# A change to a kernel

A Trainium2 kernel in raw Bass. Each change is traced through the code before it is run; then its result is given, and at the end why.

## The inputs

From the reference program:

~~~python
D_MODEL = 1024
BATCH = 1
SEQ = 512
DEPTH = 2
PLE_DIM = 256
N_EVEN = (DEPTH + 1) // 2
N_ODD = DEPTH // 2
A_WIDTH = D_MODEL // 2
A_GROUPS = 4
A_GROUP_DIM = A_WIDTH // A_GROUPS
A_CHUNK = 128
B_HEADS = 4
B_HEAD_DIM = (D_MODEL // 2) // B_HEADS
B_WIDTH = B_HEADS * B_HEAD_DIM
B_CONV = 4
B_CHUNK = 64
C_HEADS = 8
C_HEAD_DIM = D_MODEL // (2 * C_HEADS)
C_VALUE_DIM = 2 * C_HEAD_DIM
Q_BLOCK = 128
D_FF = 4 * D_MODEL
EVEN_IN = 2 * A_WIDTH + 4 * B_WIDTH + 2 * B_HEADS
NORM_EPS = 1e-6
RES_SCALE = 0.5
CHUNK = 64
CONV_DIM = D_MODEL // 2
CONV_WIDTH = 3
HG_HEADS = 4
HG_DK = 128
HG_DV = (D_MODEL // 2) // HG_HEADS
HG_FDIM = HG_HEADS * HG_DK
HG_WIDTH = HG_HEADS * HG_DV
SB_HEADS = 16
SB_HEAD_DIM = D_MODEL // SB_HEADS
SB_WIDTH = SB_HEADS * SB_HEAD_DIM
D_FF_2 = 4 * D_MODEL
N_EVEN_2 = (DEPTH + 1) // 2
N_ODD_2 = DEPTH // 2
AB_IN = 3 * CONV_DIM + 2 * HG_FDIM + 2 * HG_WIDTH
AB_MIX = CONV_DIM + HG_WIDTH
EPS = 1e-6
_drawn_inputs = setup_inputs
def setup_inputs(seed=0):
    out = dict(first_inputs(seed))
    for name, value in second_inputs(seed + 1).items():
        if name != "x":
            out[name + "_2"] = value
    return out
def setup_inputs(seed=0):
    import zlib
    import numpy as np
    out = dict(_drawn_inputs(seed))
    spreads = {}
    factors = {'gmlp_v_gain': 3.249,
     'attn_q_gain': 2.854,
     'attn_k_gain': 3.046,
     'ln_ple': 4.688,
     'norm_mix_2': 6.713,
     'norm_mlp_2': 46.01,
     'hg_norm_2': 200.0,
     'lb_logits_2': 8.0,
     'q_norm_2': 200.0,
     'k_norm_2': 200.0,
     'w_qkv_2': 8.0,
     'w_out_c_2': 8.0}
    for name, (base, spread) in spreads.items():
        noise = np.random.default_rng([zlib.crc32(name.encode()), seed]).standard_normal(out[name].shape)
        drawn = base * np.exp(spread * noise) if base else spread * noise
        out[name] = __import__('jax').numpy.asarray(drawn.astype(out[name].dtype))
    for name, factor in factors.items():
        out[name] = (out[name] * factor).astype(out[name].dtype)
    return out
~~~

## The kernel

This version passes the check below. Parts that the changes do not touch are left out, as marked.

~~~python
import math
from contextlib import ExitStack
import concourse.bass as bass
from concourse import mybir
F32 = mybir.dt.float32
F32R = mybir.dt.float32r
I32 = mybir.dt.int32
U32 = mybir.dt.uint32
ALU = mybir.AluOpType
ACT = mybir.ActivationFunctionType
AX_X = mybir.AxisListType.X
P = 128
T = 512
NT = T // P
# ... lines 15 to 24 left out
        self.sem, self.names, self.n = sem, list(names), 0
# ... lines 26 to 49 left out
def program(nc: bass.Bass, dram, out, upto="end"):
    rows, col, n_tables = vector_rows()
    ctx = ExitStack()
    with ctx:
        def sb(name, shape, dt=F32):
            return ctx.enter_context(nc.sbuf_tensor(name, shape, dt))
        def sem(name):
            return ctx.enter_context(nc.semaphore(name))
# ... lines 58 to 68 left out
        ident = sb("ident", [P, P])
# ... lines 70 to 72 left out
        upper_s = sb("upper_s", [P, P])
        lower_s = sb("lower_s", [P, P])
        ident_r = sb("ident_r", [P, P], F32R)
        barred = sb("barred", [P, P], F32R)
# ... lines 77 to 87 left out
        pair = [ctx.enter_context(nc.psum_tensor(f"pair{i}", [P, 2, T], F32)) for i in range(3)]
# ... lines 89 to 154 left out
        def take(shape):
            n = int(math.prod(shape))
            a = arena[:, arena_at[0]:arena_at[0] + n]
            arena_at[0] += n
            assert arena_at[0] <= scratch_size, arena_at
            if len(shape) == 2:
                a = a.rearrange("p (a b) -> p a b", b=shape[1])
            if len(shape) == 3:
                a = a.rearrange("p (a b c) -> p a b c", b=shape[1], c=shape[2])
            return a
# ... lines 165 to 361 left out
        def setup_scalar(act):
            setup_loads(act)
            for n in range(8):
                act.wait_ge(x_turned, n + 1)
                nc.scalar.activation(h[:, n, :], ps[2 + n % 2][:, :], ACT.Copy).then_inc(x_copied, 1)
            act.wait_ge(small_load, n_small)
            nc.scalar.activation(neg_exp_a, gates_b[:, 0:4], ACT.Exp).then_inc(acted, 1)
            act.wait_ge(for_act, 1)
            nc.scalar.activation(small[:, 40:42], small[:, 38:40], ACT.Exp).then_inc(acted, 1)
            act.wait_ge(for_act, 2)
            nc.scalar.activation(small[:, 56:68], small[:, 44:56], ACT.Exp).then_inc(acted, 1)
# ... lines 373 to 413 left out
        def ada_finish(v, layer):
            v.wait_ge(ada_turned, 6 * layer + 8)
            at = 48 * layer
            nc.vector.tensor_tensor(mod[:, at:at + 48], ps[6][:, 0:48], vt[:, col["ada_b_2"] + at:col["ada_b_2"] + at + 48],
                                    ALU.add).then_inc(mod_ready, 1)
# ... lines 419 to 423 left out
        def setup_vector(v):
# ... lines 425 to 458 left out
            for i in range(2):
                link(nc.vector.tensor_tensor(lam_in[:, 2 * i, :], lam_in[:, 2 * i, :], lam_in[:, 2 * i + 1, :], ALU.mult))
                link(nc.vector.tensor_reduce(small[:, 38 + i:39 + i], lam_in[:, 2 * i, :], AX_X, ALU.add))
# ... lines 462 to 470 left out
            link(nc.vector.tensor_scalar(lam, small[:, 40:41], small[:, 41:42], LAM_INIT, ALU.subtract, ALU.add))
            link(nc.vector.tensor_scalar(neg_lam, lam, -1.0, None, ALU.mult))
            link(nc.vector.tensor_tensor(small[:, 68:72], small[:, 56:60], small[:, 60:64], ALU.add))
            link(nc.vector.tensor_tensor(small[:, 68:72], small[:, 68:72], small[:, 64:68], ALU.add))
            link(nc.vector.reciprocal(small[:, 72:76], small[:, 68:72]))
            link(nc.vector.tensor_tensor(lb, small[:, 56:60], small[:, 72:76], ALU.mult))
            link(nc.vector.tensor_scalar(one_minus_lb, lb, -1.0, 1.0, ALU.mult, ALU.add))
# ... lines 478 to 489 left out
        X, M = (x_hi, x_lo), (m_hi, m_lo)
# ... lines 491 to 514 left out
        def norm_add(v, i, k):
# ... lines 516 to 518 left out
            nc.vector.tensor_tensor(rb[:, 1, :], rb[:, 1, :], squares(k), ALU.add).then_inc(*norm_dve(f"acc{k}"))
# ... lines 520 to 542 left out
        def norm_root(act, i):
# ... lines 544 to 547 left out
            nc.scalar.activation(rs[:, :], rb[:, 1, :], ACT.Exp, scale=-0.5).then_inc(*norm_act("rstd"))
# ... lines 549 to 561 left out
        def full_low(v, i, k, tiles):
            f = FULL.index(i)
            v.wait_ge(*full_act.at(f, f"hi{k}"))
            nc.vector.scalar_tensor_tensor(out=x_lo[:, k, :], in0=tiles[:, k % 3, :], scalar=norm_gain(i, k)[1],
                                           in1=x_hi[:, k, :].bitcast(F32), op0=ALU.add,
# ... lines 567 to 582 left out
        def gate_col(block2_layer, half, n):
            if block2_layer is None:
                return 1.0
            c = 48 * block2_layer + 24 * half + 16 + n
            return mod[:, c:c + 1]
        def add_chunk(v, q, j, n, gate, wide=False):
            v.wait_ge(*done(q, j))
            bank = ps[j] if wide else ps[j % 2]
            nc.vector.scalar_tensor_tensor(out=h[:, n, :], in0=bank[:, :], scalar=gate, in1=h[:, n, :],
                                           op0=ALU.mult, op1=ALU.add).then_inc(bank_free[j], 1)
        OUTS = ["out_e", "out_o", "out_ab", "out_c"]
        out_done, out_added = sem("out_done"), sem("out_added")
        def out_count(name, half, n):
            return 4 * (2 * OUTS.index(name) + half) + n // 2 + 1
        def in_bank_0(name, half):
            return half == 0 and name in ("out_o", "out_c")
        def half_bank(name, half, n):
            return ps[0] if in_bank_0(name, half) else ps[n % 2]
        def half_part(pe, name, half, n, places, mixed=None):
            q, j = quads[name] + half, n // 2
            bank = half_bank(name, half, n)
            hi, lo = M
            for k in places:
                if k == 0:
                    pe.wait_ge(*ready(q, j))
                if k == 0 and in_bank_0(name, half):
                    pe.wait_ge(*(half_added(name, half, n - 1) if n else freed(q - 1, 3)))
                elif k == 0:
# ... lines 611 to 613 left out
                    if half and n == 0:
                        pe.wait_ge(out_added, out_count(name, 0, 6))
                    if n >= 2 and n % 2 == 0:
                        pe.wait_ge(out_added, out_count(name, half, n - 2))
                    if n >= 2 and n % 2:
                        pe.wait_ge(*freed(q, j - 1))
                if mixed is not None:
                    pe.wait_ge(*mixed(4 * half + k))
                at, x = 2 * k + n % 2, 4 * half + k
# ... lines 623 to 627 left out
        def half_done(name, half, n):
            return done(quads[name] + half, n // 2) if n % 2 else (out_done, out_count(name, half, n))
        def half_added(name, half, n):
            return freed(quads[name] + half, n // 2) if n % 2 else (out_added, out_count(name, half, n))
        def add_half(v, name, half, n, gate):
            v.wait_ge(*half_done(name, half, n))
            nc.vector.scalar_tensor_tensor(out=h[:, n, :], in0=half_bank(name, half, n)[:, :], scalar=gate,
                                           in1=h[:, n, :], op0=ALU.mult, op1=ALU.add
# ... lines 636 to 682 left out
        def mlp_scalar(act, i, norm_before, next_norm):
            mid_hi, _ = mlp_tiles(i)[1]
            if norm_before in RAW_INTO:
                norm_root(act, norm_before)
            for u, q, quarter in mlp_quarters(act, i):
# ... lines 688 to 693 left out
                for n in range(8):
# ... lines 695 to 699 left out
                    nc.scalar.activation(mid_hi[:, n, :], tt[:, n % 3, :], ACT.Copy).then_inc(*mlp_act(f"hi{n}"))
# ... lines 701 to 753 left out
        ple_pe = Steps(sem("ple_pe"), ["p0", "p1"] + [f"proj{n}" for n in range(8)])
        ple_act = Steps(sem("ple_act"), ["p0", "p1"])
        ple_dve = Steps(sem("ple_dve"), [f"mul{n}" for n in range(8)] + ["add"])
# ... lines 757 to 759 left out
        def ple_tensor(pe, i, norm_before):
            q = quads[f"ple{i}"]
            def turned_p():
                pe.wait_ge(ple_load, 32 * i + 32)
                pe.wait_ge(*freed(q - 1, 3))
                for k in range(2):
                    for b in range(NT):
                        last = nc.tensor.transpose(ps[3 + k][:, b * P:(b + 1) * P], p_in[:, b, k * P:(k + 1) * P], ident[:, :])
                    last.then_inc(*ple_pe(f"p{k}"))
                norm_tensor(pe, norm_before)
            for n in range(8):
# ... lines 771 to 774 left out
                if n < 2:
                    pe.wait_ge(*ple_act.at(i, "p1"))
# ... lines 777 to 782 left out
        def ple_scalar(act, i, norm_before, next_norm):
            for k in range(2):
                act.wait_ge(*ple_pe.at(i, f"p{k}"))
                nc.scalar.activation(p_t[:, k, :], ps[3 + k][:, :], ACT.Copy).then_inc(*ple_act(f"p{k}"))
# ... lines 787 to 798 left out
        def ple_vector(v, i, norm_before, next_norm):
# ... lines 800 to 808 left out
            for n in range(8):
# ... lines 810 to 818 left out
                nc.vector.tensor_tensor(h[:, n, :], h[:, n, :], tt[:, n % 3, :], ALU.add).then_inc(ple_add, 1)
# ... lines 820 to 825 left out
        ple_dve.names.remove("add")
        ple_add = sem("ple_add")
        def rsqrt(act, steps, unit, name, src, dst, tmp, scale):
            nc.scalar.activation(tmp, src, ACT.Ln, scale=scale, bias=eps_col).then_inc(*steps(f"{name}_ln"))
            act.wait_ge(*steps.at(unit, f"{name}_ln"))
            nc.scalar.activation(dst, tmp, ACT.Exp, scale=-0.5).then_inc(*steps(f"{name}_rs"))
# ... lines 832 to 841 left out
        def gmlp_tensor(pe):
# ... lines 843 to 851 left out
            for g in range(4):
# ... lines 853 to 860 left out
                for b in range(NT):
                    last = nc.tensor.transpose(ps[4][:, b * P:(b + 1) * P], gm_xc[:, b * P:(b + 1) * P], ident[:, :])
# ... lines 863 to 870 left out
        def gmlp_scalar(act):
# ... lines 872 to 880 left out
            for g in range(4):
# ... lines 882 to 886 left out
                nc.scalar.activation(gm_nat.rearrange("p b t -> p (b t)"), ps[4][:, :], ACT.Copy).then_inc(*gmlp_act("nat"))
# ... lines 888 to 890 left out
                nc.scalar.activation(m_hi[:, g, :], tt[:, 0, :], ACT.Copy).then_inc(*gmlp_act("hi"))
        def gmlp_vector(v):
            for g in range(4):
# ... lines 894 to 896 left out
                nc.vector.scalar_tensor_tensor(out=gm_xc, in0=ps[2][:, :], scalar=-1.0 / P, in1=gm_v, op0=ALU.mult,
                                               op1=ALU.add).then_inc(*gmlp_dve("xc"))
# ... lines 899 to 903 left out
                nc.vector.scalar_tensor_tensor(out=blocks(gm_s), in0=blocks(ps[5][:, :]), scalar=vt[:, c:c + 1],
                                               in1=over_blocks(gmlp_bs[:, g, :]), op0=ALU.mult,
                                               op1=ALU.add).then_inc(*gmlp_dve("s"))
# ... lines 907 to 920 left out
        def gates_turn(pe):
            pe.wait_ge(*gates_act.at(0, "raw"))
            for b in range(NT):
                last = nc.tensor.transpose(ps[5][:, b * 8:b * 8 + 8], ga_raw[0:8, b * P:(b + 1) * P], ident[0:8, 0:8])
# ... lines 925 to 929 left out
        def gates_scalar(act):
            act.wait_ge(*gates_pe.at(0, "logits"))
            nc.scalar.activation(ga_raw[0:8, :], ps[6][0:8, :], ACT.Copy).then_inc(*gates_act("raw"))
# ... lines 933 to 939 left out
            nc.scalar.activation(ga_e, ga_e, ACT.Exp, scale=-1.0).then_inc(*gates_act("exp"))
            act.wait_ge(*gates_act.at(0, "exp"))
            nc.scalar.activation(ga_e, ga_e, ACT.Ln, bias=1.0).then_inc(*gates_act("ln"))
        def gates_first(v):
            v.wait_ge(*gates_pe.at(0, "turn"))
            logits = ps[5][:, 0:32].rearrange("p (b e) -> p b e", e=8)
            nc.vector.tensor_tensor(ga_x, logits[:, :, 4:8], gates_b[:, 4:8].unsqueeze(1).to_broadcast([P, NT, 4]),
                                    ALU.add).then_inc(*gates_dve("x"))
            nc.vector.tensor_copy(small[:, 37:38], ones[:, 0:1]).then_inc(*gates_dve("copy"))
        def gates_rest(v):
            v.wait_ge(*gates_act.at(0, "ln"))
            nc.vector.scalar_tensor_tensor(out=ga_x, in0=ga_x, scalar=0.0, in1=ga_e, op0=ALU.max,
                                           op1=ALU.add).then_inc(*gates_dve("sp"))
            v.wait_ge(*gates_dve.at(0, "sp"))
            nc.vector.tensor_tensor(g_nat[:, :, :], ga_x, neg_exp_a.unsqueeze(1).to_broadcast([P, NT, 4]),
# ... lines 955 to 982 left out
        delta_act = Steps(sem("delta_act"), ["kb", "kd", "vb"]
# ... lines 984 to 996 left out
        def delta_tensor(pe):
# ... lines 998 to 1027 left out
            for u in range(4):
# ... lines 1029 to 1040 left out
                def turned(bank, src, step):
                    for b in range(NT):
                        s = slice(b * P, (b + 1) * P)
                        last = nc.tensor.transpose(ps[bank][:, s], src[:, s], ident[:, :])
# ... lines 1045 to 1101 left out
        def delta_scalar(act):
            def decays_first(u):
                act.wait_ge(*dfront_pe.at(u, "rows_g"))
                nc.scalar.activation(dl_eg, ps[2][:, :], ACT.Exp).then_inc(*dfront_act("eg"))
                act.wait_ge(*dfront_dve.at(u, "gc_col"))
                nc.scalar.activation(egcol, gccol, ACT.Exp).then_inc(*dfront_act("egc"))
            def decays_rest(u):
                act.wait_ge(*dfront_dve.at(u, "dt_arg"))
                nc.scalar.activation(dl_dt, dl_dt, ACT.Exp).then_inc(*dfront_act("dt"))
                act.wait_ge(*dfront_dve.at(u, "kd_arg"))
                nc.scalar.activation(kdcol, kdcol, ACT.Exp).then_inc(*dfront_act("kd_col"))
# ... lines 1113 to 1126 left out
            def z_raw(u):
                act.wait_ge(*done(quads["delta"] + u, 3))
                nc.scalar.activation(dl_z, ps[1][:, :], ACT.Copy).then_inc(bank_free[3], 1)
# ... lines 1130 to 1132 left out
            def o_high(u):
                act.wait_ge(*delta_out_dve.at(u, "o_g"))
                nc.scalar.activation(m_hi[:, 4 + u, :], tt[:, 0, :], ACT.Copy).then_inc(*delta_out_act("o_hi"))
# ... lines 1136 to 1146 left out
            for u in range(4):
                def scaled(dst, src, cols, step):
                    for b in range(NT):
                        s = slice(b * P, (b + 1) * P)
                        last = nc.scalar.activation(dst[:, s], src[:, s], ACT.Copy, scale=cols[:, b:b + 1])
                    last.then_inc(*delta_act(step))
                def taken(dst, bank, step, n=T):
                    act.wait_ge(*delta_pe.at(u, {"y": "turn"}.get(step[0], step[0]) + step[1:]))
                    nc.scalar.activation(dst, ps[bank][:, 0:n], ACT.Copy).then_inc(*delta_act(step))
                act.wait_ge(*delta_pe.at(u, "k_turn"))
                act.wait_ge(*dfront_dve.at(u, "be"))
                scaled(dl_kb, ps[6], becol, "kb")
# ... lines 1159 to 1196 left out
                nc.scalar.activation(dl_o, ps[2][:, :], ACT.Copy).then_inc(*delta_out_act("o_raw"))
# ... lines 1198 to 1201 left out
        def delta_vector(v):
# ... lines 1203 to 1206 left out
            def conv(u, i, steps=range(4)):
                x, buf = (("q", dl_q), ("k", dl_k), ("v", dl_v))[i]
                src = ps[i % 2]
                for n in steps:
# ... lines 1211 to 1215 left out
                    else:
                        v.wait_ge(*dconv_dve.at(u, f"{x}_tap{n - 1}"))
                        ins = nc.vector.scalar_tensor_tensor(out=buf[:, n:T], in0=src[:, 0:T - n], scalar=t,
                                                             in1=buf[:, n:T], op0=ALU.mult, op1=ALU.add)
# ... lines 1220 to 1225 left out
            def columns(u):
# ... lines 1227 to 1234 left out
                for b in range(NT):
                    last = nc.vector.tensor_scalar(dl_bdiag[:, b, :], ident[:, :], bcol[:, b:b + 1], -1.0, ALU.mult, ALU.mult)
# ... lines 1237 to 1284 left out
            for u in range(4):
# ... lines 1286 to 1293 left out
                nc.vector.tensor_copy(blocks(dl_x), over_blocks(ident[:, :])).then_inc(*delta_dve("x_i"))
                nc.vector.tensor_copy(blocks(dl_y), over_blocks(ident[:, :])).then_inc(*delta_dve("y_i"))
# ... lines 1296 to 1317 left out
                for l in range(1, LEVELS):
# ... lines 1319 to 1324 left out
                    nc.vector.tensor_tensor(left(dl_x, n), left(dl_x, n), packed(ps[4][:, 0:T // 2], n), ALU.add
# ... lines 1326 to 1347 left out
                for b in range(3):
# ... lines 1349 to 1352 left out
                    else:
                        v.wait_ge(*delta_pe.at(u, f"o{b}"))
                        nc.vector.scalar_tensor_tensor(out=dl_s, in0=dl_s, scalar=decay[:, b:b + 1],
                                                       in1=ps[5][:, s], op0=ALU.mult, op1=ALU.add
# ... lines 1357 to 1373 left out
        class Front:
            def __init__(self, name, out, q, k, v, nat):
                self.out, self.raw = out, name == "attn"
                self.quad, self.q, self.k, self.v, self.nat = name, q, k, v, nat
                self.q_summed, self.k_summed, self.v_turned = (sem(f"{name}_{x}") for x in ("q_sum", "k_sum", "v_turn"))
                self.q_rooted = Steps(sem(f"{name}_q_root"), ["sq", "q_ln", "q_rs"])
                self.k_rooted = Steps(sem(f"{name}_k_root"), ["sq", "k_ln", "k_rs"])
                self.v_nat, self.q_n, self.k_n = (sem(f"{name}_{x}") for x in ("v_nat", "q_n", "k_n"))
# ... lines 1382 to 1403 left out
            def parts(self, pe, u, i, half):
                if (u, i) in OUT_BESIDE:
                    for n, ks in OUT_BESIDE[u, i][half]:
                        half_part(pe, self.out, 0, n, ks)
                    return
                if (u, i) == (6, 1):
                    return self.part(pe, "v", 7, range(4 * half, 4 * half + 4))
                x, w, ks = ((("v", u, range(0, 4)), ("v", u, range(4, 8))),
                            (("q", u + 2, range(0, 3)), ("q", u + 2, range(3, 6))),
                            (("q", u + 2, range(6, 8)), ("k", u + 2, range(0, 3))),
                            (("k", u + 2, range(3, 6)), ("k", u + 2, range(6, 8))))[i][half]
# ... lines 1415 to 1433 left out
            def v_turn(self, pe, w, bank_read):
# ... lines 1435 to 1440 left out
                for b in range(NT):
                    last = nc.tensor.transpose(ps[1][:, b * P:(b + 1) * P], v[:, b * P:(b + 1) * P], ident[:, :])
                last.then_inc(self.v_turned, 1)
            def taken(self, act, x, w, buf):
# ... lines 1445 to 1447 left out
                nc.scalar.activation(buf, bank[:, :], ACT.Copy).then_inc(bank_free[j % 4], 1)
# ... lines 1449 to 1472 left out
            def v_natural(self, act, w):
                act.wait_ge(self.v_turned, w + 1)
                nc.scalar.activation(self.nat, ps[1][:, :], ACT.Copy).then_inc(self.v_nat, 1)
# ... lines 1476 to 1483 left out
        N_ITEMS = 8 * NT
# ... lines 1485 to 1488 left out
        def rising(g):
            u, b = divmod(g, NT)
            return u, b, b, (b + 1) * P
# ... lines 1492 to 1508 stand in the diff
        def at_col(g, what):
            c = 8 * (g % 4) + 2 * ("max", "sum", "inv", "lam").index(what)
            return at_small[:, c:c + 2]
        def at_bank(u):
            return ps[1] if u < 7 else ps[7]
        def attn_constants():
            for c in range(NT):
                last = nc.vector.tensor_scalar(at_bias[:, c * P:(c + 1) * P], idx[:, :], -1.0, float(384 - c * P),
                                               ALU.mult, ALU.add)
            last.then_inc(bias_made, 1)
            nc.vector.wait_ge(bias_made, 1)
            nc.vector.tensor_scalar(at_o, at_bias, 0.0, BIG, ALU.is_lt, ALU.mult).then_inc(bias_made, 1)
            nc.vector.wait_ge(bias_made, 2)
            nc.vector.tensor_tensor(at_bias, at_bias, at_o, ALU.add).then_inc(bias_made, 1)
            nc.vector.wait_ge(bias_made, 3)
            nc.vector.tensor_scalar(at_dist, at_bias, -1.0, None, ALU.mult).then_inc(bias_made, 1)
        def attn_tensor(pe):
            f = at_front
            def scores(g):
                if g >= N_ITEMS:
                    return
                u, i, b, n = item(g)
# ... lines 1531 to 1545 stand in the diff
                pe.wait_ge(f.v_nat, u + 1)
                if u + 2 < 8:
                    pe.wait_ge(*f.q_rooted.at(u + 2, "q_ln"))
                for kb in range(NT):
                    last = nc.tensor.matmul(at_bank(u)[:, kb * P:T], at_nat[:, kb * P:(kb + 1) * P], at_w[:, kb, kb * P:T],
                                            start=(kb == 0), stop=(kb == NT - 1), skip_group_check=True)
# ... lines 1552 to 1563 left out
            f.q_sum(pe, 1, ps[1])
            for g in range(N_ITEMS):
                u, i, b, n = item(g)
                f.parts(pe, u, i, 0)
# ... lines 1568 to 1574 stand in the diff
                f.parts(pe, u, i, 1)
                if i == 3:
                    values(u)
                scores(g + 3)
# ... lines 1579 to 1585 left out
        def attn_scalar(act):
            f = at_front
            def exps(g):
                if g >= N_ITEMS:
                    return
# ... lines 1591 to 1597 stand in the diff
                act.wait_ge(at_pv, u + 1)
                nc.scalar.activation(at_o, at_bank(u)[:, :], ACT.Copy).then_inc(*at_mix("o_raw"))
                act.wait_ge(*at_mix.at(u, "o_raw"))
                nc.scalar.activation(at_sq, at_o, ACT.Square).then_inc(*at_mix("o_sq"))
# ... lines 1602 to 1604 left out
            def o_high(u):
                act.wait_ge(at_o_t, u + 1)
                nc.scalar.activation(m_hi[:, u, :], tt[:, 0, :], ACT.Copy).then_inc(at_o_hi, 1)
# ... lines 1608 to 1624 left out
            for g in range(N_ITEMS):
# ... lines 1626 to 1638 left out
                act.wait_ge(at_turn, g + 1)
                nc.scalar.activation(at_w[:, 0:b + 1, b * P:(b + 1) * P],
                                     pair[g % 3][:, 0, 0:n].rearrange("p (k t) -> p k t", t=P), ACT.Copy).then_inc(at_kept, 1)
# ... lines 1642 to 1649 left out
                    f.squared(act, "k", u + 2)
            raw(7)
            o_root(7, ps[6])
            o_high(7)
# ... lines 1654 to 1670 stand in the diff
                                               op1=ALU.mult).then_inc(at_o_t, 1)
            def rest(u):
# ... lines 1673 to 1679 stand in the diff
            full_low(v, 3, 0, at_w)
            f.rooted(v, "q", 0)
            full_low(v, 3, 1, at_w)
            f.rooted(v, "k", 0)
# ... lines 1684 to 1689 left out
            full_low(v, 3, 5, at_w)
            full_low(v, 3, 6, at_w)
            full_low(v, 3, 7, at_w)
            maxima(0)
# ... lines 1694 to 1700 stand in the diff
                nc.vector.tensor_scalar(at_col(g, "lam"), at_col(g, "inv"), neg_lam, None, ALU.mult).then_inc(*at_share("lam"))
                nc.vector.tensor_scalar(p0, p0, at_col(g, "inv")[:, 0:1], None, ALU.mult).then_inc(*at_share("p0"))
                v.wait_ge(*at_share.at(g, "p0"))
                nc.vector.scalar_tensor_tensor(out=p0, in0=p1, scalar=at_col(g, "lam")[:, 1:2], in1=p0, op0=ALU.mult,
                                               op1=ALU.add).then_inc(*at_share("diff"))
                for n_out in out_ends(u, i, 0):
                    add_half(v, "out_o", 0, n_out, 1.0)
                if g == 0:
                    f.rooted(v, "k", 1)
# ... lines 1710 to 1716 stand in the diff
                    f.k_normal(v, u + 1, k_gain)
                if i == 2 and u:
                    rest(u - 1)
                for n_out in out_ends(u, i, 1):
# ... lines 1721 to 1724 left out
        st_q, st_k = [take([T]) for _ in range(2)], [take([T]) for _ in range(2)]
        st_v, st_nat = take([T]), take([T])
        st_log = [take([2, T]) for _ in range(3)]
        st_sp, st_sum = take([2, T]), take([2, T])
        st_w = take([2 * NT, T]).rearrange("p (r k) t -> p r k t", r=2)
        st_front = Front("stick", "out_c", st_q, st_k, st_v, st_nat)
# ... lines 1731 to 1736 stand in the diff
            return ps[1] if u < 7 else ps[7]
        def stick_tensor(pe):
            f = st_front
            def scores(g):
                if g >= N_ITEMS:
                    return
                u, i, b, n = rising(g)
                if i == 0:
# ... lines 1745 to 1760 stand in the diff
                for kb in range(NT):
                    for r in range(2):
                        last = nc.tensor.matmul(pv_bank(u)[64 * r:64 * r + 64, kb * P:T],
                                                st_nat[:, kb * P + 64 * r:kb * P + 64 * r + 64],
                                                st_w[:, r, kb, kb * P:T], start=(kb == 0), stop=(kb == NT - 1),
                                                skip_group_check=True)
                last.then_inc(st_pv, 1)
# ... lines 1768 to 1776 left out
            for g in range(N_ITEMS):
                u, i, b, n = rising(g)
                f.parts(pe, u, i, 0)
                pe.wait_ge(st_weight, g + 1)
                for r in range(2):
                    for kb in range(b + 1):
                        last = nc.tensor.transpose(pair[g % 3][:, r, kb * P:(kb + 1) * P],
                                                   st_log[g % 3][:, r, kb * P:(kb + 1) * P], ident[:, :])
                last.then_inc(st_turn, 1)
# ... lines 1786 to 1795 left out
        def stick_scalar(act):
            f = st_front
            def soft(g):
                if g >= N_ITEMS:
                    return
                u, i, b, n = rising(g)
                buf = st_log[g % 3][:, :, 0:n]
                act.wait_ge(st_z, g + 1)
                nc.scalar.activation(buf, pair[g % 3][:, :, 0:n], ACT.Abs).then_inc(*st_soft("abs"))
                act.wait_ge(*st_soft.at(g, "abs"))
                nc.scalar.activation(buf, buf, ACT.Exp, scale=-1.0).then_inc(*st_soft("exp"))
                act.wait_ge(*st_soft.at(g, "exp"))
                nc.scalar.activation(buf, buf, ACT.Ln, bias=1.0).then_inc(*st_soft("ln"))
            def mixed(u):
                act.wait_ge(st_pv, u + 1)
                nc.scalar.activation(m_hi[:, u, :], pv_bank(u)[:, :], ACT.Copy).then_inc(st_hi, 1)
# ... lines 1812 to 1820 left out
            for g in range(N_ITEMS):
                u, i, b, n = rising(g)
                buf = st_log[g % 3][:, :, 0:n]
                act.wait_ge(*st_item.at(g, "lw"))
                nc.scalar.activation(buf, buf, ACT.Exp).then_inc(st_weight, 1)
# ... lines 1826 to 1829 left out
                if i == 2:
                    f.squared(act, "q", u + 2)
                    f.v_natural(act, u)
# ... lines 1833 to 1842 stand in the diff
                    f.taken(act, "v", 7, sq[:, 0, :])
                if i == 3:
                    f.squared(act, "k", u + 2)
            mixed(7)
        def stick_vector(v):
            f = st_front
            k_gain = vt[:, col["k_norm_2"]:col["k_norm_2"] + 1]
            def rest(u):
# ... lines 1851 to 1858 stand in the diff
                sp, total = st_sp[:, :, 0:n], st_sum[:, :, 0:n]
                v.wait_ge(*st_soft.at(g, "ln"))
                nc.vector.scalar_tensor_tensor(out=sp, in0=z, scalar=0.0, in1=buf, op0=ALU.max, op1=ALU.add
                                               ).then_inc(*st_item("sp"))
# ... lines 1863 to 1870 stand in the diff
                    rest(u - 1)
                if i == 1 and u < 7:
                    f.q_normal(v, u + 1, q_gain_s)
# ... lines 1874 to 1876 left out
                                               ).then_inc(*st_item("lb"))
                v.wait_ge(*st_item.at(g, "lb"))
                nc.vector.tensor_tensor(buf[:, :, 0:n - 1], buf[:, :, 0:n - 1], total[:, :, 1:n], ALU.subtract
# ... lines 1880 to 1885 stand in the diff
        hg_qs, hg_ks, hg_bs, hg_gs, hg_scs = take([2, T]), take([2, T]), take([2, T]), take([2, T]), take([2, T])
        hg_f, hg_v, hg_reset, hg_es, hg_zs = take([T]), take([T]), take([T]), take([2, T]), take([2, T])
        hg_eb, hg_qd, hg_kd, hg_kn, hg_vn, hg_o = (take([T]) for _ in range(6))
# ... lines 1889 to 1918 left out
        def hgrn_tensor(pe):
            def whole(q_j, ks=range(ND)):
                dense(pe, *q_j, x_hi, x_lo, ks=ks)
            def turned(bank, src, step):
                for b in range(NT):
                    s = slice(b * P, (b + 1) * P)
                    last = nc.tensor.transpose(ps[bank][:, s], src[:, s], ident[:, :])
# ... lines 1926 to 2008 left out
        def hgrn_scalar(act):
            def conv(n):
                if n:
                    act.wait_ge(*conv_dve.at(n - 1, "t"))
                for c, buf in enumerate((cv_b, cv_c)):
                    q, j = conv_chunk(n, c)
                    act.wait_ge(*done(q, j))
                    nc.scalar.activation(buf, ps[j % 2][:, :], ACT.Copy).then_inc(bank_free[j], 1)
            def conv_high(n):
                act.wait_ge(*conv_dve.at(n, "t"))
                nc.scalar.activation(m_hi[:, n, :], tt[:, 0, :], ACT.Copy).then_inc(*conv_act("hi"))
# ... lines 2020 to 2032 left out
            def plain(u, x, buf):
                q, j = hgrn_chunk(u, x)
                act.wait_ge(*done(q, j))
                nc.scalar.activation(buf, ps[j % 2][:, :], ACT.Copy).then_inc(bank_free[j], 1)
            def decay(u, l):
# ... lines 2038 to 2042 left out
                nc.scalar.activation(e, e, ACT.Exp, scale=-1.0).then_inc(*steps(f"e{l}"))
# ... lines 2044 to 2046 left out
            def o_high(u):
                act.wait_ge(*hout_dve.at(u, "o_g"))
                nc.scalar.activation(m_hi[:, 4 + u, :], tt[:, 0, :], ACT.Copy).then_inc(*hout_act("o_hi"))
# ... lines 2050 to 2059 left out
            for u in range(4):
                decay(u, 1)
                nc.scalar.activation(hg_eb, hg_bs[:, u % 2, :], ACT.Exp).then_inc(*hgrn_act("eb"))
                decay(u, 2)
                act.wait_ge(*hgrn_dve.at(u, "kd_arg"))
                nc.scalar.activation(hg_kd, hg_kd, ACT.Exp).then_inc(*hgrn_act("kd"))
# ... lines 2066 to 2069 left out
                nc.scalar.activation(hg_vn, ps[7][:, :], ACT.Copy).then_inc(*hgrn_act("vn"))
                decay(u, 4)
                act.wait_ge(*hgrn_pe.at(u, "k_turn"))
                nc.scalar.activation(hg_kn, ps[5][:, :], ACT.Copy).then_inc(*hgrn_act("kn"))
# ... lines 2074 to 2086 left out
                nc.scalar.activation(hg_o, ps[2][:, :], ACT.Copy).then_inc(*hout_act("o_raw"))
# ... lines 2088 to 2091 left out
        def hgrn_vector(v):
# ... lines 2093 to 2096 left out
            def conv(n):
# ... lines 2098 to 2104 left out
                for s in (1, 2):
                    v.wait_ge(*conv_dve.at(n, f"y{s - 1}"))
                    nc.vector.scalar_tensor_tensor(out=cv_y[:, s:T], in0=cv_u[:, 0:T - s], scalar=taps[2 - s],
                                                   in1=cv_y[:, s:T], op0=ALU.mult, op1=ALU.add
# ... lines 2109 to 2115 left out
            def forget(u):
                q, j = hgrn_chunk(u, "f")
                v.wait_ge(*freed(q, j))
                nc.vector.tensor_scalar(hg_f, hg_f, one_minus_lb[:, u:u + 1], lb[:, u:u + 1], ALU.mult, ALU.add
                                        ).then_inc(*hfront_dve("f"))
                v.wait_ge(*hfront_dve.at(u, "f"))
                nc.vector.tensor_scalar(hg_ks[:, u % 2, :], hg_f, -1.0, 1.0, ALU.mult, ALU.add).then_inc(*hfront_dve("k"))
# ... lines 2123 to 2127 left out
            def summed(u):
                v.wait_ge(*hfront_act.at(u, "ln"))
                nc.vector.tensor_tensor_scan(hg_bs[:, u % 2, :], hg_reset, hg_f, 0.0, ALU.mult, ALU.add
                                             ).then_inc(*hfront_dve("b"))
                v.wait_ge(*hfront_dve.at(u, "b"))
            def to_boundary(u, l):
# ... lines 2134 to 2138 left out
                nc.vector.tensor_tensor(neighbours(hg_es[:, g % 2, :], l), b,
                                        b[:, :, n // 2 - 1:n // 2].to_broadcast([P, T // n, n]), ALU.subtract
# ... lines 2141 to 2154 left out
            def take_level(u, l):
# ... lines 2156 to 2158 left out
                mask = higher(level[:, l, :], l).unsqueeze(1).to_broadcast([P, NT, P // n, n // 2]).bitcast(U32)
# ... lines 2160 to 2184 left out
            for u in range(4):
# ... lines 2186 to 2188 left out
                kd_last = blocks(hg_bs[:, u % 2, :])[:, :, P - 1:P].to_broadcast([P, NT, P])
# ... lines 2190 to 2192 left out
                nc.vector.tensor_tensor(blocks(hg_scs[:, u % 2, :]), blocks(ps[5][:, :]), over_blocks(ident[:, :]), ALU.mult
# ... lines 2194 to 2235 left out
                for b in (1, 2):
                    s, last_token = slice(b * P, (b + 1) * P), (b + 1) * P - 1
                    v.wait_ge(*hgrn_dve.at(u, f"s{b - 1}"))
                    nc.vector.scalar_tensor_tensor(out=hg_s[:, b, :], in0=hg_s[:, b - 1, :],
                                                   scalar=hg_eb[:, last_token:last_token + 1], in1=ps[7][:, s],
                                                   op0=ALU.mult, op1=ALU.add).then_inc(*hgrn_dve(f"s{b}"))
# ... lines 2242 to 2296 left out
        def finish_tensor(pe):
            for i in range(8):
                b, half = divmod(i, 2)
                if i >= 2:
                    pe.wait_ge(*fin_act.at(0, f"b{i - 2}"))
                for n in range(4):
                    last = nc.tensor.transpose(ps[2 + i % 2][:, n * P:(n + 1) * P],
                                               h[:, 4 * half + n, b * P:(b + 1) * P], ident[:, :])
                last.then_inc(*fin_pe(f"b{i}"))
        def finish_scalar(act):
            for i in range(8):
                b, half = divmod(i, 2)
                act.wait_ge(*fin_pe.at(0, f"b{i}"))
                nc.scalar.activation(out_rows[:, b, half * T:(half + 1) * T], ps[2 + i % 2][:, :],
                                     ACT.Copy).then_inc(*fin_act(f"b{i}"))
# ... lines 2312 to 2319 left out
        def _(sp):
# ... lines 2321 to 2324 left out
        def _(pool):
# ... lines 2326 to 2328 left out
        def _(pe):
# ... lines 2330 to 2336 left out
        def _(act):
# ... lines 2338 to 2344 left out
        def _(v):
# ... lines 2346 to 2371 left out
~~~

## The check

Each version is built for the chip and then run in the instruction-level simulator with its race detector on. The run must end, and the outputs must be finite and agree with the reference within bounds. A version can fail by a data race, a semaphore race, a deadlock, NaN or inf, wrong values, a read of memory that it has not written, or a refusal by the build. The simulator fills memory that was never written with NaN and refuses most reads of bytes that still belong to an earlier tile.

## Change 1, to the kernel above

~~~diff
--- before.py
+++ after.py
@@ -1492,17 +1492,15 @@
         arena_at[0] = 0
         at_q, at_k = [take([T]) for _ in range(2)], [take([T]) for _ in range(2)]
         at_v, at_nat = take([T]), take([T])
-        at_pr = [take([2, T]) for _ in range(2)]
+        at_pr = [take([2, T]) for _ in range(3)]
         at_w = take([NT, T])
         at_bias, at_o, at_sq, at_rb, at_ln = take([T]), take([T]), take([T]), take([T]), take([T])
-        at_dist = sb("at_dist", [P, T], F32R)[:, :]
-        at_eyes = sb("at_eyes", [P, 2, P], F32R)
-        at_eye = [at_eyes[:, i, :] for i in range(2)]
+        at_dist = sb("at_dist", [P, T])[:, :]
         at_small = take([4 * 8])
         bias_made = sem("bias_made")
         at_front = Front("attn", "out_o", at_q, at_k, at_v, at_nat)
         at_z, at_turn, at_pv, at_o_summed = sem("at_z"), sem("at_turn"), sem("at_pv"), sem("at_o_sum")
-        at_max, at_exp, at_kept, at_eyed = sem("at_max"), sem("at_exp"), sem("at_kept"), sem("at_eyed")
+        at_max, at_exp, at_kept, at_sloped = sem("at_max"), sem("at_exp"), sem("at_kept"), sem("at_sloped")
         at_share = Steps(sem("at_share"), ["inv", "lam", "p0", "diff"])
         at_mix = Steps(sem("at_mix"), ["o_raw", "o_sq", "o_ln", "o_rs"])
         at_o_t, at_o_hi, at_o_lo = sem("at_o_t"), sem("at_o_hi"), sem("at_o_lo")
@@ -1531,15 +1529,12 @@
                 if i == 0:
                     pe.wait_ge(f.q_n, u + 1)
                     pe.wait_ge(f.k_n, u + 1)
-                    pe.wait_ge(at_eyed, u + 1)
                 if g >= 3:
                     pe.wait_ge(at_kept, g - 2)
                 for r in range(2):
                     half = slice(64 * r, 64 * r + 64)
-                    nc.tensor.matmul(pair[g % 3][:, r, 0:n], at_q[u % 2][half, b * P:(b + 1) * P],
-                                     at_k[u % 2][half, 0:n], start=True, stop=False)
-                for r in range(2):
-                    last = nc.tensor.matmul(pair[g % 3][:, r, 0:n], at_eye[u % 2], at_dist[:, T - n:T], start=False, stop=True)
+                    last = nc.tensor.matmul(pair[g % 3][:, r, 0:n], at_q[u % 2][half, b * P:(b + 1) * P],
+                                            at_k[u % 2][half, 0:n], start=True, stop=True)
                 last.then_inc(at_z, 1)
             def values(u):
                 pe.wait_ge(at_kept, NT * u + NT)
@@ -1568,7 +1563,7 @@
                 pe.wait_ge(*at_share.at(g, "diff"))
                 for kb in range(b + 1):
                     last = nc.tensor.transpose(pair[g % 3][:, 0, kb * P:(kb + 1) * P],
-                                               at_pr[g % 2][:, 0, kb * P:(kb + 1) * P], ident[:, :])
+                                               at_pr[g % 3][:, 0, kb * P:(kb + 1) * P], ident[:, :])
                 last.then_inc(at_turn, 1)
                 if i == 0 and u:
                     o_sum(u - 1, ps[1])
@@ -1591,7 +1586,7 @@
                 u, i, b, n = item(g)
                 act.wait_ge(at_max, g + 1)
                 for r in range(2):
-                    nc.scalar.activation(at_pr[g % 2][:, r, 0:n], pair[g % 3][:, r, 0:n], ACT.Exp,
+                    nc.scalar.activation(at_pr[g % 3][:, r, 0:n], at_pr[g % 3][:, r, 0:n], ACT.Exp,
                                          bias=at_col(g, "max")[:, r:r + 1], accum_out=at_col(g, "sum")[:, r:r + 1]
                                          ).then_inc(at_exp, 1)
             def raw(u):
@@ -1654,17 +1649,21 @@
         def attn_vector(v):
             f = at_front
             k_gain = vt[:, col["attn_k_gain"]:col["attn_k_gain"] + 1]
-            def eye(u):
-                if u == 0:
-                    v.wait_ge(bias_made, 4)
-                nc.vector.tensor_scalar(at_eye[u % 2], ident[:, :], 0.5 ** (u + 1), None, ALU.mult).then_inc(at_eyed, 1)
             def maxima(g):
                 if g >= N_ITEMS:
                     return
                 u, i, b, n = item(g)
                 v.wait_ge(at_z, g + 1)
-                nc.vector.tensor_reduce(at_col(g, "max"), pair[g % 3][:, :, 0:n], AX_X, ALU.max, negate=True
-                                        ).then_inc(at_max, 1)
+                if g == 0:
+                    v.wait_ge(bias_made, 4)
+                if g >= 3:
+                    v.wait_ge(at_turn, g - 2)
+                sloped = at_pr[g % 3][:, :, 0:n]
+                nc.vector.scalar_tensor_tensor(out=sloped, in0=at_dist[:, T - n:T].unsqueeze(1).to_broadcast([P, 2, n]),
+                                               scalar=0.5 ** (u + 1), in1=pair[g % 3][:, :, 0:n], op0=ALU.mult,
+                                               op1=ALU.add).then_inc(at_sloped, 1)
+                v.wait_ge(at_sloped, g + 1)
+                nc.vector.tensor_reduce(at_col(g, "max"), sloped, AX_X, ALU.max, negate=True).then_inc(at_max, 1)
             def turned_o(u):
                 v.wait_ge(*at_mix.at(u, "o_rs"))
                 nc.vector.scalar_tensor_tensor(out=tt[:, 0, :], in0=at_o, scalar=sub_gain, in1=at_rb, op0=ALU.mult,
@@ -1673,7 +1672,6 @@
                 v.wait_ge(at_o_hi, u + 1)
                 nc.vector.tensor_tensor(m_lo[:, u, :], tt[:, 0, :], m_hi[:, u, :].bitcast(F32), ALU.subtract
                                         ).then_inc(at_o_lo, 1)
-            eye(0)
             v.wait_ge(*norm_act.at(3, "rstd"))
             full(v, 3, 0, at_w)
             full(v, 3, 1, at_w)
@@ -1694,7 +1692,7 @@
             maxima(1)
             for g in range(N_ITEMS):
                 u, i, b, n = item(g)
-                p0, p1 = at_pr[g % 2][:, 0, 0:n], at_pr[g % 2][:, 1, 0:n]
+                p0, p1 = at_pr[g % 3][:, 0, 0:n], at_pr[g % 3][:, 1, 0:n]
                 v.wait_ge(at_exp, 2 * g + 2)
                 nc.vector.reciprocal(at_col(g, "inv"), at_col(g, "sum")).then_inc(*at_share("inv"))
                 v.wait_ge(*at_share.at(g, "inv"))
@@ -1710,7 +1708,6 @@
                 maxima(g + 2)
                 if i == 0 and u < 7:
                     f.q_normal(v, u + 1, q_gain_o)
-                    eye(u + 1)
                 if i == 1 and u:
                     turned_o(u - 1)
                 if i == 1 and u < 7:
@@ -1731,6 +1728,10 @@
         st_z, st_turn, st_pv = sem("st_z"), sem("st_turn"), sem("st_pv")
         st_soft = Steps(sem("st_soft"), ["abs", "exp", "ln"])
         st_weight, st_kept, st_hi = sem("st_weight"), sem("st_kept"), sem("st_hi")
+        st_diag, st_masked = sem("st_diag"), sem("st_masked")
+        st_seen = at_dist
+        def st_kept_by(g):
+            return 3 * (g // NT) + g % NT
         st_item = Steps(sem("st_item"), ["sp", "sum", "lb", "lw"])
         st_lo = sem("st_lo")
         def pv_bank(u):
@@ -1745,16 +1746,17 @@
                     pe.wait_ge(f.q_n, u + 1)
                     pe.wait_ge(f.k_n, u + 1)
                 if g >= 3:
-                    pe.wait_ge(st_kept, g - 2)
+                    pe.wait_ge(st_diag, g - 2)
+                    if st_kept_by(g - 3):
+                        pe.wait_ge(st_kept, st_kept_by(g - 3))
                 for r in range(2):
                     half = slice(64 * r, 64 * r + 64)
-                    nc.tensor.matmul(pair[g % 3][:, r, 0:n], st_q[u % 2][half, b * P:(b + 1) * P],
-                                     st_k[u % 2][half, 0:n], start=True, stop=False)
-                for r in range(2):
-                    last = nc.tensor.matmul(pair[g % 3][:, r, n - P:n], ident_r[:, :], barred[:, :], start=False, stop=True)
+                    last = nc.tensor.matmul(pair[g % 3][:, r, 0:n], st_q[u % 2][half, b * P:(b + 1) * P],
+                                            st_k[u % 2][half, 0:n], start=True, stop=True)
                 last.then_inc(st_z, 1)
             def values(u):
-                pe.wait_ge(st_kept, NT * u + NT)
+                pe.wait_ge(st_kept, st_kept_by(NT * u + 3))
+                pe.wait_ge(st_diag, NT * u + NT)
                 pe.wait_ge(f.v_nat, u + 1)
                 if u + 2 < 8:
                     pe.wait_ge(*f.q_rooted.at(u + 2, "q_ln"))
@@ -1833,10 +1835,11 @@
                 if i == 3:
                     f.q_root(act, u + 2, ps[1])
                 soft(g + 2)
-                act.wait_ge(st_turn, g + 1)
-                nc.scalar.activation(st_w[:, :, 0:b + 1, b * P:(b + 1) * P],
-                                     pair[g % 3][:, :, 0:n].rearrange("p r (k t) -> p r k t", t=P), ACT.Copy
-                                     ).then_inc(st_kept, 1)
+                if b:
+                    act.wait_ge(st_diag, g + 1)
+                    nc.scalar.activation(st_w[:, :, 0:b, b * P:(b + 1) * P],
+                                         pair[g % 3][:, :, 0:n - P].rearrange("p r (k t) -> p r k t", t=P), ACT.Copy
+                                         ).then_inc(st_kept, 1)
                 if i == 0 and u < 7:
                     f.taken(act, "v", u, st_v)
                 if (u, i) == (6, 1):
@@ -1851,8 +1854,18 @@
                 v.wait_ge(st_hi, u + 1)
                 nc.vector.tensor_tensor(m_lo[:, u, :], pv_bank(u)[:, :], m_hi[:, u, :].bitcast(F32), ALU.subtract
                                         ).then_inc(st_lo, 1)
+            def diagonal(g):
+                u, i, b, n = rising(g)
+                v.wait_ge(st_turn, g + 1)
+                if g >= NT:
+                    v.wait_ge(st_pv, u)
+                nc.vector.tensor_tensor(st_w[:, :, b, b * P:(b + 1) * P], pair[g % 3][:, :, n - P:n],
+                                        upper_s[:, :].unsqueeze(1).to_broadcast([P, 2, P]), ALU.mult).then_inc(st_diag, 1)
+            nc.vector.memset(st_seen[:, 0:T - P], 1.0)
+            nc.vector.tensor_copy(st_seen[:, T - P:T], lower_s[:, :]).then_inc(st_masked, 1)
             f.q_normal(v, 0, q_gain_s)
             f.k_normal(v, 0, k_gain)
+            v.wait_ge(st_masked, 1)
             for g in range(N_ITEMS):
                 u, i, b, n = rising(g)
                 z, buf = pair[g % 3][:, :, 0:n], st_log[g % 3][:, :, 0:n]
@@ -1863,8 +1876,11 @@
                 v.wait_ge(*st_item.at(g, "sp"))
                 for r in range(2):
                     back = st_sp[:, r, 0:n][:, ::-1]
-                    last = nc.vector.tensor_tensor_scan(st_sum[:, r, 0:n][:, ::-1], back, back, 0.0, ALU.add, ALU.max)
+                    last = nc.vector.tensor_tensor_scan(st_sum[:, r, 0:n][:, ::-1], back, st_seen[:, T - n:T][:, ::-1], 0.0,
+                                                        ALU.add, ALU.mult)
                 last.then_inc(*st_item("sum"))
+                if g:
+                    diagonal(g - 1)
                 for n_out in out_ends(*divmod(g - 1, NT), 1):
                     add_half(v, "out_c", 0, n_out, gate_col(1, 0, n_out))
                 if i == 1 and u:
@@ -1880,6 +1896,7 @@
                                         ).then_inc(*st_item("lw"))
                 for n_out in out_ends(u, i, 0):
                     add_half(v, "out_c", 0, n_out, gate_col(1, 0, n_out))
+            diagonal(N_ITEMS - 1)
             add_half(v, "out_c", 0, 7, gate_col(1, 0, 7))
             rest(7)
         arena_at[0] = 0
~~~

### Trace

1. Hunks in diff order.
- Declarations: `at_pr` goes from 2 to 3 slots, `at_dist` becomes F32, `at_eyes` goes, `at_eyed` becomes `at_sloped`.
- Attention scores: the wait on `at_eyed` and the two bias matmuls go; both remaining matmuls use `start=True, stop=True`.
- Transposes, `exps` and `p0, p1` index `g % 3`; `exps` reads `at_pr`, not `pair`.
- `eye` goes; `maxima` writes slope times distance plus scores into `at_pr`, then reduces it.
- Stick: `st_diag`, `st_masked`, `st_seen = at_dist` and `st_kept_by` appear; the mask matmul goes.
- Stick `scores` and `values` wait on `st_diag` and the recounted `st_kept`.
- ACT copies only the blocks below the diagonal, if `b`, after `st_diag`.
- Vector gains `diagonal`, fills `st_seen`, and its scan changes to ADD then MULT.

2. Space. Attention's arena use was 4T+2T+4T+4T+5T+32 = 19T+32 and is now 21T+32 = 10784 floats. Stick takes 4T+2T+6T+4T+8T = 24T = 12288 from the same arena, so the assertion in `take` holds. `at_dist` keeps its bytes and `at_eyes` frees 1 KiB. Two more semaphores are made; the total cannot be formed here. `at_w`, `at_bias` and `at_o` move by 2T. Where `attn_constants` is called is left out, so whether an earlier stage still owns those bytes cannot be traced.

3. Slope arithmetic. `at_dist` is `-at_bias`, the old matmul's moving operand; the eye carried `0.5 ** (u + 1)`. The new instruction computes `at_dist * 0.5 ** (u + 1) + pair`, the same sum. Shapes are `[P, 2, n]` for both inputs and output, with one PSUM input and one in SBUF, which the Trainium skill allows VectorE (at most one tensor input from PSUM). At n=512 each r fills exactly one 2 KiB bank of its own.

4. Is `at_dist` written before g=0? `v.wait_ge(bias_made, 4)` moved from `eye(0)` into `maxima(0)`, ahead of the first read. Later items run behind it on the same engine.

5. Slots of `at_pr`. Items 0, 1 and 2 use fresh slots. `maxima(3)` waits for `at_turn` 1, the transposes of item 0 from slot 0. A middle item, 17, waits for 15, meaning item 14 in slot 2; item 31 waits for 29, meaning item 28. ACT's Exp and the vector blend precede that transpose through `at_exp` and `diff`. `exps(g)` waits for `at_max` g+1, and the reduction follows `at_sloped` g+1. The in-place activation has equal input and output patterns.

6. Does the new `at_turn` wait close a cycle? `maxima(g+2)` runs after `diff(g)` and wants `at_turn` g, which needs `diff(g-1)`. It also wants `at_z` g+3, from `scores(g+2)` late in PE trip g-1, after those transposes. Nothing extra is demanded.

7. Waits lost with `eye`: PE's `at_eyed` u+1 guarded the operands of the bias matmuls, the eye and `at_dist`. Overwriting `at_q` by `q_normal(u+1)` in trip 4u follows `maxima(4u+2)`, which waited for `at_z` 4u+3, beyond every score of u-1. Overwriting `pair` is ordered by `at_kept`: the slope read precedes Exp, the blend, the transpose and the keep.

8. Stick counts. ACT increments `st_kept` for items 1, 2, 3, 5 and so on. `st_kept_by` gives 0, 1, 2, 3, 3, 4 for items 0 to 5 and 24 for item 31. `scores(3)` waits for `st_diag` 1 alone; `scores(4)` waits for 2 and `st_kept` 1; `values(7)` waits for 24 and 32. Each target matches.

9. Could the later diagonal step deadlock? Late in PE trip g comes `scores(g+3)`, needing `diagonal(g)` in vector trip g+1. That trip first needs `st_soft` ln of g+1, issued by ACT in trip g-1 from scores made in PE trip g-2. `diagonal(g)` needs `st_turn` g+1, earlier in PE trip g. ACT calls `soft(g+2)` before its diagonal wait, so ln of g+1 is not trapped behind it.
At a head boundary, `values(u)` needs `diagonal(4u+3)` in vector trip 4u+4, before that trip's `rest` and `lb`. Its ln comes from ACT trip 4u+2. `diagonal(31)` runs after the loop, before the last `add_half` and `rest(7)`.

10. ACT work now behind the diagonal wait: `taken` for v at i=0 has b=0 and no such wait. `squared` for k at (u,3) follows `diagonal(4u+3)`, reached early in vector trip 4u+4. The call to `mixed(u-1)` is left out; the printed tail after the copy does not hold it.

11. Bytes of `st_w`. Vector writes block (b, b), ACT writes blocks 0 to b-1, and PE reads `kb*P:T` of row kb, all covered. For u=1, `diagonal(4)` waits for `st_pv` 1 before overwriting; ACT's copy follows `st_diag`, so it inherits that order. In PSUM, vector reads the diagonal before ACT reads the same banks, and `scores(g+3)` waits for both.

12. Mask values. The scan computes `(sp + state) * seen`, from the last key downward. If `lower_s` is the strict 0/1 triangle its name suggests, unreachable keys hold the sum at 0 and sums start at the first allowed key. Unmasked weights there are exp of a log-sigmoid, at most 1, so the multiplication by `upper_s` gives a finite zero. Their setup lines are left out.

13. `st_seen` reuses `at_dist`. Every read of it was completed by a vector wait on `at_sloped`. The fill ends with `st_masked`, awaited before the first scan; the memset precedes the copy on a strict FIFO engine, as the skill states for VectorE. For b=0 the slice is the triangle alone; for b=3 it is 384 ones plus the triangle. Both scan inputs are SBUF tensors on all partitions, so they start in one quadrant.

14. Weighing. No printed line yields a fault. The riskiest access is the split writing of `st_w` with `pair` read by two engines; `v.wait_ge(st_pv, u)` and `act.wait_ge(st_diag, g + 1)` close it. Remaining doubt lies in the moved arena offsets and unseen mask contents. The forecast is a pass.

Verdict before the run: it passes the check (chance of passing: 82 in 100).

### Result

The version passed the check. It also gave the right result on a Trainium2 chip.

## Why change 1 passed

A near version failed with a data race:

~~~text
PsumBankConflict: PSUM bank conflict (core 0): Activation READ(pair1) and the earlier DVE READ(pair1) both use PSUM bank 4, partitions 0-31, and nothing orders them: the earlier instruction is DVE instruction #1470 and engine Activation is only synchronized with DVE instructions through #1466.
Prior Instruction I-18438 : DVE TensorTensor wait:S[st_turn]>=2 out=[dt.float32@arena_set+8832:[[12288, 128], [2048, 2], [1, 128]]] in=[dt.float32@pair1_set+128:[[1024, 128], [512, 2], [1, 128]], dt.float32@upper_s_set:[[128, 128], [0, 2], [1, 128]]] op=AluOpType.mult  update:S[st_diag]++1
[cut]
~~~

From that version to this one:

~~~diff
--- before.py
+++ after.py
@@ -1837,5 +1837,5 @@
                 soft(g + 2)
                 if b:
-                    act.wait_ge(st_turn, g + 1)
+                    act.wait_ge(st_diag, g + 1)
                     nc.scalar.activation(st_w[:, :, 0:b, b * P:(b + 1) * P],
                                          pair[g % 3][:, :, 0:n - P].rearrange("p r (k t) -> p r k t", t=P), ACT.Copy
~~~

The likeliest break is the split evacuation of `pair[g % 3]`. `diagonal(g)` has VectorE read columns `n - P:n` of both halves, while ScalarE copies `0:n - P` of the same two banks. The columns are disjoint, but PSUM is guarded by bank and quadrant. The Trainium skill gives the rule: two engines on one bank and quadrant collide, ScalarE read against VectorE read included, even at disjoint columns.

`act.wait_ge(st_diag, g + 1)` closes it, because `diagonal(g)` raises `st_diag` on its own multiply and that multiply follows `st_turn` g+1. PE's `scores(g + 3)` then waits for both `st_diag` and `st_kept` (for item 0, which ScalarE does not copy, `st_diag` alone) before it overwrites the banks.

The near version had `act.wait_ge(st_turn, g + 1)` there, so both readers were released by the same transposes with nothing between them. Its message fits item 1: `wait:S[st_turn]>=2`, `pair1`, offset 128 = n - P with n = 256, and `update:S[st_diag]++1`. Activation was synchronized with DVE only through #1466, while the multiply was #1470. The Activation instruction itself is cut; it is likely item 1's copy. Message and skill agree.

The trace in hindsight. The forecast was right. One detail of step 9 is false: vector trip 4u+4 has i = 0 and holds no `rest`, since `rest(u - 1)` is called at `i == 1`, so `rest(u)` runs in trip 4u+5; that is later still, and the conclusion stands. Step 11 decided it: "vector reads the diagonal before ACT reads the same banks", and step 14 named the same wait that the near version lacks. The counts hold on recount: `st_kept_by` gives 0, 1, 2, 3, 3, 4 and 24 for item 31; 21T+32 is 10784 and 24T is 12288, the row length in the message. Step 12 rested on the name of `lower_s` and unseen mask contents, step 2 on the unseen call of `attn_constants`, and step 10 on the left-out call of `mixed`. The pass, in the simulator and on the chip, settles those doubts for this version.

To carry over. When one PSUM evacuation is split between VectorE and ScalarE, check that one engine waits on a semaphore raised by the other's own instruction: disjoint columns, or a shared wait on the producer, do not order two reads of one bank and quadrant.
